# A change to a kernel

A Trainium2 kernel in raw Bass. Each change is traced through the code before it is run; then its result is given, and at the end why.

## The inputs

From the reference program:

~~~python
D_MODEL = 4096
BATCH = 1
SEQ = 256
DEPTH = 1
HEAD_DIM = 128
Q_BLOCK = 128
SUPER_LEN = 1024
ROPE_THETA = 10000.0
NORM_EPS = 1e-6
SB_HEADS = 4
DSA_HEADS = 4
DSA_KV_HEADS = 1
DSA_IDX_HEADS = 4
DSA_IDX_DIM = 64
DSA_TOPK = 256
NSA_HEADS = 4
NSA_KV_HEADS = 1
NSA_CMP_LEN = 32
NSA_CMP_STRIDE = 16
NSA_SLC_LEN = 32
NSA_N_SEL = 8
NSA_WINDOW = 512
NSA_FORCED_SCORE = 1e4
DIL_PATTERNS = ((128, 1), (512, 4), (2048, 16))
DIL_GROUPS = len(DIL_PATTERNS)
DIL_HEADS_PER_GROUP = 2
DIL_MAX_WINDOW = max(w for w, _ in DIL_PATTERNS)
N_BRANCHES = 4
GATE_RANK = 256
PEER_HEADS = 8
PEER_N_KEYS = 64
PEER_EXPERTS = PEER_N_KEYS ** 2
PEER_KEY_DIM = 128
PEER_TOPK = 16
SB_W = SB_HEADS * HEAD_DIM
DSA_Q_W = DSA_HEADS * HEAD_DIM
DSA_KV_W = DSA_KV_HEADS * HEAD_DIM
DSA_IQ_W = DSA_IDX_HEADS * DSA_IDX_DIM
NSA_Q_W = NSA_HEADS * HEAD_DIM
NSA_KV_W = NSA_KV_HEADS * HEAD_DIM
DIL_Q_W = DIL_GROUPS * DIL_HEADS_PER_GROUP * HEAD_DIM
DIL_KV_W = DIL_HEADS_PER_GROUP * HEAD_DIM
def setup_inputs(seed: int = 0) -> dict:
    key = jax.random.key(seed)
    ks = jax.random.split(key, 16)
    def nrm(k, shape, scale):
        return jax.random.normal(k, shape, jnp.float32) * scale
    return {
        'x': nrm(ks[0], (BATCH, SEQ, D_MODEL), 1.0),
        'norm_mix': 1.0 + nrm(ks[1], (DEPTH, D_MODEL), 0.02),
        'w_in': nrm(ks[2], (DEPTH, D_MODEL, IN_WIDTH), D_MODEL ** -0.5),
        'qk_gain': 1.0 + nrm(ks[3], (DEPTH, N_QK_GAINS, HEAD_DIM), 0.02),
        'nsa_pe': nrm(ks[4], (DEPTH, 2, NSA_CMP_LEN, HEAD_DIM), 0.1),
        'nsa_w1': nrm(ks[5], (DEPTH, 2, NSA_CMP_LEN, HEAD_DIM, HEAD_DIM), (NSA_CMP_LEN * HEAD_DIM) ** -0.5),
        'nsa_w2': nrm(ks[6], (DEPTH, 2, HEAD_DIM, HEAD_DIM), HEAD_DIM ** -0.5),
        'gate_down': nrm(ks[7], (DEPTH, D_MODEL, GATE_RANK), D_MODEL ** -0.5),
        'gate_up': nrm(ks[8], (DEPTH, N_BRANCHES, GATE_RANK, D_MODEL), GATE_RANK ** -0.5),
        'w_branch': nrm(ks[9], (DEPTH, BRANCH_WIDTH, D_MODEL), SB_W ** -0.5),
        'w_out': nrm(ks[10], (DEPTH, D_MODEL, D_MODEL), D_MODEL ** -0.5),
        'norm_ffn': 1.0 + nrm(ks[11], (DEPTH, D_MODEL), 0.02),
        'peer_wq': nrm(ks[12], (DEPTH, D_MODEL, PEER_HEADS * PEER_KEY_DIM), D_MODEL ** -0.5),
        'peer_subkeys': nrm(ks[13], (DEPTH, PEER_HEADS, 2, PEER_N_KEYS, PEER_KEY_DIM // 2), (PEER_KEY_DIM // 2) ** -0.5),
        'peer_u': nrm(ks[14], (DEPTH, PEER_EXPERTS, D_MODEL), D_MODEL ** -0.5),
        'peer_v': nrm(ks[15], (DEPTH, PEER_EXPERTS, D_MODEL), (PEER_HEADS * PEER_TOPK) ** -0.5),
    }
def setup_inputs(seed=0):
    import zlib
    import numpy as np
    out = dict(_drawn_inputs(seed))
    spreads = {}
    factors = {'norm_mix': 3.2, 'qk_gain': 8.0, 'nsa_pe': 3.708, 'norm_ffn': 23.199}
    for name, (base, spread) in spreads.items():
        noise = np.random.default_rng([zlib.crc32(name.encode()), seed]).standard_normal(out[name].shape)
        drawn = base * np.exp(spread * noise) if base else spread * noise
        out[name] = __import__('jax').numpy.asarray(drawn.astype(out[name].dtype))
    for name, factor in factors.items():
        out[name] = (out[name] * factor).astype(out[name].dtype)
    return out
~~~

## The kernel

This version passes the check below. Parts that the changes do not touch are left out, as marked.

~~~python
import numpy as np
import concourse.bass as bass
from concourse import mybir
F32 = mybir.dt.float32
F32R = mybir.dt.float32r
BF16 = mybir.dt.bfloat16
U32 = mybir.dt.uint32
ALU = mybir.AluOpType
ACT = mybir.ActivationFunctionType
AX = mybir.AxisListType.X
P = 128
S = 256
NT = S // P
D = 4096
KT = D // P
HD = 128
# ... lines 17 to 26 left out
NCOL = 5456
# ... lines 28 to 32 left out
def in_cols(g):
    return slice(max(FIRST + 512 * (g - 1), 0), FIRST + 512 * g)
# ... lines 35 to 42 left out
RING = 4
LEAD = RING - 1
# ... lines 45 to 63 left out
NCMP = (S - 32) // 16 + 1
PH, PK = 8, 16
KB = 1024
NX2 = 24
# ... lines 68 to 94 stand in the diff
ROW_WIDTHS = ((0, 1, 16), (1, 2, 8), (3, 4, 4), (7, 8, 2), (15, 1, 1))
NPAIR = sum(n * w for _, n, w in ROW_WIDTHS)
UNITS = 4
# ... lines 98 to 102 left out
SCATTER_AT = PICKS_TURN + LEAD + 2
ROUND_AT = {SCATTER_AT + n + n // 11: n for n in range(ROUNDS)}
PUT_END = max(ROUND_AT) + LEAD + 1
# ... lines 106 to 120 left out
def build(nc, io):
# ... lines 122 to 124 left out
    MG0 = RG0 + 12 * RING * KB
    CN0 = MG0 + 32 * KB
    def at(name, shape, dt, off):
        return nc.alloc_sbuf_tensor_at(name, shape, dt, offset=off)
    cursor = [CN0]
    def const(name, shape, dt=F32):
        t = at(name, shape, dt, cursor[0])
        cursor[0] += (int(np.prod(shape[1:])) * 4 + 31) // 32 * 32
        assert cursor[0] <= nc.sbuf_usable_end, name
        return t
    xt_hi = at("xt_hi", [P, KT, S], F32R, XT0)
    xt_lo = at("xt_lo", [P, KT, S], F32R, XT0 + 32 * KB)
    w_raw = at("w_raw", [P, RING, 1024], F32, RG0)
    w_hi = at("w_hi", [P, RING, 1024], F32R, RG0 + 4 * RING * KB)
# ... lines 139 to 145 stand in the diff
    probs_of = [at(f"probs{h}", [P, 6, (h + 1) * P], F32, MG0 + 16 * KB) for h in range(NT)]
    probs_t = at("probs_t", [P, 2, 4, P], F32, MG0 + 22 * KB)
    sel_mask = at("sel_mask", [P, NT, S], F32, MG0 + 26 * KB)
    idx_tmp = at("idx_tmp", [P, S], F32, MG0 + 28 * KB)
    idx_sum = at("idx_sum", [P, S], F32, MG0 + 29 * KB)
    rope_tmp = at("rope_tmp", [P, 8 * HD], F32, MG0 + 28 * KB)
# ... lines 152 to 155 left out
    PJ0 = cursor[0]
    proj = const("proj", [P, NT, NCOL])
    row = NCOL * 4
    def over(name, shape, col):
        first = PJ0 + col * 4 // 512 * 512
        second = PJ0 + (row + col * 4 + (0 if col else 511)) // 512 * 512
        return at(name + "_hi", shape, F32R, first), at(name + "_lo", shape, F32R, second)
    warm = at("warm", [P, 5 * P], BF16, PJ0)
    ot = {b: over("ot_" + b, [P, NT, MIX_K[b], P], OUT_COL[b]) for b in MERGE}
# ... lines 165 to 170 stand in the diff
    gains = const("gains", [P, 8, HD])
    cmp_mask = const("cmp_mask", [P, NT, NCMP])
    pe_t = const("pe_t", [P, 2, 32])
# ... lines 174 to 179 stand in the diff
    kt_cmp = at("kt_cmp", [P, NCMP], F32, MG0 + 7 * KB + 512)
    stick_z = [at(f"stick_z{u}", [P, 2, STICK_W], F32, XT0 + (8 + 12 * u) * KB) for u in range(2)]
    stick_e = [at(f"stick_e{u}", [P, 2, STICK_W], F32, XT0 + (12 + 12 * u) * KB) for u in range(2)]
# ... lines 183 to 185 left out
    x2_hi = at("x2_hi", [P, NX2, S], F32R, PJ0)
    x2_lo = at("x2_lo", [P, NX2, S], F32R, PJ0 + NX2 * KB)
    x3_hi = at("x3_hi", [P, KT - NX2, S], F32R, XT0 + 40 * KB)
    x3_lo = at("x3_lo", [P, KT - NX2, S], F32R, XT0 + 48 * KB)
    cursor[0] = PJ0 + 2 * NX2 * KB
# ... lines 191 to 230 left out
    def piece(n, parts=P):
        used[0] += n
        return small[0:parts, used[0] - n:used[0]]
# ... lines 234 to 238 left out
    nsa_gate, top8, k_ms, k_rstd = piece(24), piece(8), piece(1, NCMP), piece(1, NCMP)
    soft_den, soft_inv = piece(16), piece(16)
    acc = nc.alloc_psum_tensor("acc", [P, 2, NT, 512], F32)
    side = nc.alloc_psum_tensor("side", [P, 4, 512], F32)
    def sems(*names):
        return [nc.alloc_semaphore(n) for n in names]
    raw_loaded = sems(*(f"raw_loaded{i}" for i in range(RING)))
    hi_ready, lo_ready, chunk_used = sems("hi_ready", "lo_ready", "chunk_used")
    warm_ready, = sems("warm_ready")
# ... lines 248 to 255 stand in the diff
    squares_done, rstd_ready, half_ready = sems("squares_done", "rstd_ready", "half_ready")
    head_ms_done, head_rstd_done, heads_ready = sems("head_ms_done", "head_rstd_done", "heads_ready")
    turned, turned_copied = sems("turned", "turned_copied")
    z_turned, z_hi_done, z_lo_done = sems("z_turned", "z_hi_done", "z_lo_done")
    index_ready, index_read, nsa_gate_ready = sems("index_ready", "index_read", "nsa_gate_ready")
    scores_ready, row_max_ready, exp_ready = sems("scores_ready", "row_max_ready", "exp_ready")
    probs_ready, probs_turned, probs_copied = sems("probs_ready", "probs_turned", "probs_copied")
    pv_done, out_hi_done, out_lo_done = sems("pv_done", "out_hi_done", "out_lo_done")
    cmp_blocks, cmp_hidden, cmp_act, cmp_out = sems("cmp_blocks", "cmp_hidden", "cmp_act", "cmp_out")
    cmp_square, cmp_rstd, cmp_normed, cmp_turned, cmp_ready = sems(
        "cmp_square", "cmp_rstd", "cmp_normed", "cmp_turned", "cmp_ready")
    stick_scores, stick_soft, stick_masked = sems("stick_scores", "stick_soft", "stick_masked")
    stick_sums, stick_arg, stick_exp, stick_weights = sems("stick_sums", "stick_arg", "stick_exp", "stick_weights")
    stick_out, stick_hi, stick_lo = sems("stick_out", "stick_hi", "stick_lo")
    gate_used, pq_turned, pq_copied = sems("gate_used", "pq_turned", "pq_copied")
    key_scores, picks_shifted, picks_exp = sems("key_scores", "picks_shifted", "picks_exp")
    picks_ready, picks_turned, picks_copied = sems("picks_ready", "picks_turned", "picks_copied")
    act_copied, = sems("act_copied")
    act_blocked, act_stored, act_moved = sems("act_blocked", "act_stored", "act_moved")
    row_copied, row_blocked, row_stored, row_moved = sems("row_copied", "row_blocked", "row_stored", "row_moved")
    branch_half, term_half = sems("branch_half", "term_half")
    last_half, last_added, last_stored = sems("last_half", "last_added", "last_stored")
    gates_hi = nc.alloc_semaphore("gates_hi")
    h_stored, h_loaded, gates_put = sems("h_stored", "h_loaded", "gates_put")
    hot_c_ready, hot_q_ready, scattered = sems("hot_c_ready", "hot_q_ready", "scattered")
    wmat_ready, wmat_hi, wmat_lo = sems("wmat_ready", "wmat_hi", "wmat_lo")
    dve_chain, act_chain, pool_chain = sems("dve_chain", "act_chain", "pool_chain")
    def chain(eng, own):
        count = [0]
        def then(instruction):
            count[0] += 1
            instruction.then_inc(own, 1)
            eng.wait_ge(own, count[0])
# ... lines 289 to 293 left out
    def flat(ap):
        return ap.rearrange("p a b -> p (a b)")
    def by_block(tile):
        return tile.rearrange("p (h a j) -> p h a j", h=NT, a=4)
    def h_tile(k):
        if k < NX2:
            return x2_hi[:, k, :], x2_lo[:, k, :]
# ... lines 301 to 306 stand in the diff
            eng.wait_ge(bank_free[(group - 1) % 2], (group - 1) // 2 + 1)
    def mix_place(slot):
# ... lines 309 to 314 left out
    MIX_OUT = {mix_end(b, n) + LEAD: (b, n) for b in MERGE for n in range(GRP)}
    GATE_OUT = {MIX_CH[b] + n * (1 + MIX_K[b] // 2) + LEAD: (b, n) for b in MERGE for n in range(GRP)}
    OUT_OUT = {CH_OUT + (n + 1) * CPG + LEAD: n for n in range(GRP)}
    XT_TURN, ROW_HI = {}, {}
    for n in range(GRP):
        for j in range(2):
            XT_TURN[mix_end("a", n) + LEAD + 2 + j] = 2 * n + j
            at_slot = {NX2 // 4: CH_WQ + LEAD, GRP - 1: CH_WQ + 11}.get(n, CH_OUT + (n + 1) * CPG + LEAD + 9)
            ROW_HI[at_slot + j] = 2 * GRP + 2 * n + j
    BLOCK = LEAD + 1
    MOVE_OUT = (BLOCK + 2, BLOCK + 3)
    MOVE_IN = BLOCK + 5
    with nc.Block() as block:
        @block.sync
        def _(sp):
            def load(src, slot, width, used_by=None):
                if used_by is not None:
                    sp.wait_ge(lo_ready, used_by)
                sp.dma_start(w_raw[:, slot, 0:width], src).then_inc(raw_loaded[slot], 16)
            def load_xt(c):
# ... lines 335 to 341 stand in the diff
            def load_in(chunk, g, slot, used_by=None):
                if used_by is not None:
                    sp.wait_ge(lo_ready, used_by)
                into = w_raw[:, slot, 0:2 * in_width(g)].rearrange("p (j n) -> p j n", j=2)
                end = FIRST + SKEW * g
                if g:
                    sp.dma_start(into[:, :, 0:512 - end], in_tile(chunk - CPG, slice(end - SKEW, W1C)))\
                        .then_inc(raw_loaded[slot], 16)
                sp.dma_start(into[:, :, in_width(g) - end:], in_tile(chunk, slice(0, end)))\
# ... lines 351 to 355 left out
            for c in range(CPG, 3 * CPG):
                load_in(c, c // CPG, c % RING, c - RING + 1)
                if 0 <= c - CPG - CONST_AT < len(constants):
                    name, t, loaded = constants[c - CPG - CONST_AT]
                    sp.dma_start(t[:], io[name]).then_inc(loaded, 16)
            for g in range(3, NG1):
# ... lines 362 to 367 stand in the diff
                         g * RING + (CH_MIX + c - RING + 1))
            for h in range(NT):
                sp.wait_ge(last_added, h + 1)
                sp.dma_start(io["out"][:, h, (GRP - 1) * 512:GRP * 512],
                             h_rows[:, h, (GRP - 1) * 512:GRP * 512]).then_inc(last_stored, 16)
            sp.wait_ge(last_stored, 16 * NT)
        @block.tensor
        def _(pe):
            def products(parity, chunk, slot, lhs, k0, width, first, last):
# ... lines 377 to 405 left out
            def warm_up():
                pe.wait_ge(warm_ready, 1)
# ... lines 408 to 434 left out
            def bank(parity, uses):
                if not (isinstance(uses, int) and uses == 0):
                    pe.wait_ge(bank_free[parity], uses)
            def turn(n):
                s, b, br, blocks = TURNS[n]
                if br == "i":
                    pe.wait_ge(ident_loaded, 32)
# ... lines 442 to 446 left out
                else:
                    pe.wait_ge(heads_ready, "bcd".index(br) * NT + NT)
# ... lines 449 to 473 left out
            def index_scores(h):
# ... lines 475 to 477 left out
                q, nk = feat["i"], (h + 1) * P
                for i in range(4):
# ... lines 480 to 497 stand in the diff
                    mm = pe.matmul(side[0:NCMP, 2, 128 * (w + 1):128 * (w + 2)], cmp_h[:, w, :], cmp_w2[:, w, :],
                                   start=True, stop=True)
                mm.then_inc(cmp_out, 1)
            def cmp_turn():
                pe.wait_ge(cmp_normed, 1)
                pe.transpose(side[:, 2, 64:64 + NCMP], k_cmp[:], ident[0:NCMP, 0:NCMP]).then_inc(cmp_turned, 1)
# ... lines 504 to 626 left out
            def scatter(n):
# ... lines 628 to 631 left out
                for t in range(HOT):
                    pe.matmul(side[:, n % 2, t * 64:(t + 1) * 64], hot_c[n % 3][:, t, :],
                              flat(hot_q[:, n % 3, t, 0:2]), start=True, stop=False)
# ... lines 635 to 637 left out
            def between(s):
                for n, t in enumerate(TURNS):
                    if t[0] == s:
                        turn(n)
                if s == Z_TURN:
# ... lines 643 to 651 stand in the diff
                    cmp_turn()
                for i, at_slot in enumerate(PASS_AT):
                    if s == at_slot:
# ... lines 655 to 659 left out
                if s in STICK_Z:
                    stick_z_scores(STICK_Z.index(s))
                if s in STICK_SUM:
                    stick_cumulate(STICK_SUM.index(s))
# ... lines 664 to 744 left out
        def _(act):
            then = chain(act, act_chain)
            act.dma_start(g_mix[:], io["g_mix"]).then_inc(g_mix_loaded, 16)
            act.dma_start(xt_raw[:, 0:2, :], io["xt"][:, 0:2, :]).then_inc(xt_loaded[0], 16)
            nc.scalar.preload_act_table(ACT.Sigmoid)
            def hi(chunk, slot, width, m4):
# ... lines 751 to 753 left out
                nc.scalar.activation(w_hi[:, slot, 0:width], w_raw[:, slot, 0:width], ACT.Copy).then_inc(hi_ready, 1)
            def squares(i, ms):
                h, half = i // 2, slice((i % 2) * 2048, (i % 2) * 2048 + 2048)
                if ms is ms_x:
                    act.wait_ge(rows_loaded[i], 16)
                    out = rows[:, h, half]
                else:
                    evacuated(act, GN_WQ - 1)
                    if i > 1:
                        act.wait_ge(squares_done, 4 + i - 1)
                    out = square[:, half]
                nc.scalar.activation(out, rows[:, h, half], ACT.Square, accum_out=ms[:, i:i + 1])\
                    .then_inc(squares_done, 1)
# ... lines 767 to 772 stand in the diff
                e.then_inc(bank_free[g % 2], 1)
# ... lines 774 to 779 stand in the diff
            def z_hi():
                act.wait_ge(z_turned, 1)
                nc.scalar.activation(zt[0][:].rearrange("p a b c -> p (a b c)"), side[:, 2, :], ACT.Copy)\
# ... lines 783 to 802 stand in the diff
                probs = probs_of[h]
                act.wait_ge(row_max_ready, i + 1)
# ... lines 805 to 809 left out
            def copy_probs(i):
                br, h, part = PASSES[i]
                heads = 2 if br == "d" else 4
# ... lines 813 to 818 stand in the diff
                    for s in range(h + 1):
                        e = nc.scalar.activation(flat(probs_t[:, s, 0:heads, :]), side[:, s, 0:heads * P], ACT.Copy)
                e.then_inc(probs_copied, 1)
            def out_hi(i):
                br, h, part = PASSES[i]
                act.wait_ge(pv_done, i + 1)
                nc.scalar.activation(flat(ot[br][0][:, h]), side[:, 3, 0:MIX_K[br] * P], ACT.Copy)\
                    .then_inc(out_hi_done, 1)
            def stick_flat(t):
                return flat(t[:])
# ... lines 829 to 846 left out
            def gates(s, b, n):
                before = MERGE.index(b) * GRP + n
                act.wait_ge(chunk_used, s - LEAD + 1)
# ... lines 850 to 853 left out
                e.then_inc(bank_free[1], 1)
# ... lines 855 to 902 left out
            def queries(n):
# ... lines 904 to 909 left out
                e.then_inc(bank_free[gn % 2], 1)
# ... lines 911 to 914 left out
            def copy_keys(n):
                act.wait_ge(key_scores, n + 1)
                for h in range(NT):
                    nc.scalar.activation(key_s[:, h, 4 * n:4 * n + 4].rearrange("p a b c -> p (a b c)"),
                                         side[:, 2 * n + h, :], ACT.Copy).then_inc(act_copied, 1)
# ... lines 920 to 923 left out
            def put_act(g):
# ... lines 925 to 931 left out
                e.then_inc(bank_free[(GN_U + g) % 2], 1)
# ... lines 933 to 942 left out
            def between(s):
                if s in ROWS_AT:
# ... lines 945 to 947 left out
                    act.dma_start(rows[:, i // 2, part], io["x"][:, i // 2, part]).then_inc(rows_loaded[i], 16)
                for at_slots, ms in ((SQUARES_X, ms_x), (SQUARES_H, ms_h)):
                    if s in at_slots:
                        squares(at_slots.index(s), ms)
                if s == FIRST_OUT:
                    evacuate_in(0)
                if s % CPG == LEAD and 2 <= s // CPG <= NG1:
                    evacuate_in(s // CPG - 1)
                for n, t in enumerate(TURNS):
                    if s == t[0] + LEAD:
                        copy_turned(n)
                if s == Z_TURN + LEAD:
                    z_hi()
# ... lines 961 to 968 stand in the diff
                        exponentials(i)
                    if s == at_slot + 8:
# ... lines 971 to 973 left out
                if s in STICK_ABS:
                    stick_scale(STICK_ABS.index(s))
                if s in STICK_EXPS:
                    stick_exps(STICK_EXPS.index(s))
                if s in STICK_EXP:
                    stick_soft_exp(STICK_EXP.index(s))
# ... lines 980 to 1014 left out
            act.wait_ge(g_mix_loaded, 16)
# ... lines 1016 to 1027 left out
        def _(dve):
            then = chain(dve, dve_chain)
            def lo(chunk, slot, width):
                dve.wait_ge(hi_ready, chunk + 1)
                nc.vector.tensor_tensor(w_lo[:, slot, 0:width], w_raw[:, slot, 0:width],
                                        w_hi[:, slot, 0:width].bitcast(F32), ALU.subtract).then_inc(lo_ready, 1)
# ... lines 1034 to 1036 left out
            def norm_piece(br, i):
                c0, roped_n, normed, spans = HEADS[br]
                h = i % 2 if i < 4 else (i - 4) // 2
                n = "bcd".index(br) * NT + h
                ms, rstd = head_ms[br, h][:, 0:normed], head_rstd[br, h][:, 0:normed]
                heads = proj[:, h, c0:c0 + normed * HD].rearrange("p (a b) -> p a b", b=HD)
# ... lines 1043 to 1049 stand in the diff
                    then(nc.vector.tensor_tensor(tmp, heads, heads, ALU.mult))
                    nc.vector.tensor_reduce(ms, tmp, AX, ALU.add).then_inc(head_ms_done, 1)
                elif i < 4:
# ... lines 1053 to 1056 left out
                    for a, b, g in spans:
                        e = nc.vector.tensor_tensor(heads[:, a:b, :], heads[:, a:b, :],
                                                    gains[:, g, :].unsqueeze(1).broadcast_to([P, b - a, HD]), ALU.mult)
                    then(e)
                else:
# ... lines 1062 to 1068 left out
                    else:
# ... lines 1070 to 1072 left out
                        nc.vector.tensor_tensor(roped, roped, tmp, ALU.add).then_inc(heads_ready, 1)
# ... lines 1074 to 1086 left out
            def select(h, last):
# ... lines 1088 to 1092 left out
                if last:
                    then(nc.vector.tensor_scalar(one, total, -2e38, NEG, ALU.is_gt, ALU.mult))
                    then(nc.vector.tensor_tensor(sel_mask[:, h, 0:nk], one, causal[:, h, 0:nk], ALU.min))
            def compressed_blocks():
                dve.wait_ge(turned_copied, 4)
                for w in range(2):
                    src = feat["b"][:, 5 + w, :].rearrange("p (n l) -> p l n", l=16)
                    for a in range(2):
# ... lines 1101 to 1107 stand in the diff
                then(nc.vector.tensor_tensor(k_sq[:], k_cmp[:], k_cmp[:], ALU.mult))
                nc.vector.tensor_reduce(k_ms, k_sq[:], AX, ALU.add).then_inc(cmp_square, 1)
            def cmp_norm():
                dve.wait_ge(cmp_rstd, 1)
                nc.vector.scalar_tensor_tensor(out=k_cmp[:], in0=k_cmp[:], scalar=k_rstd, in1=gains[0:NCMP, 3, :],
                                               op0=ALU.mult, op1=ALU.mult).then_inc(cmp_normed, 1)
            def cmp_copy():
                dve.wait_ge(cmp_turned, 1)
                nc.vector.tensor_copy(v_cmp[:], side[0:NCMP, 2, 256:384])
                nc.vector.tensor_copy(kt_cmp[:], side[:, 2, 64:64 + NCMP]).then_inc(cmp_ready, 1)
            def mask_scores(i):
                br, h, part = PASSES[i]
                nk = key_count(br, h, part)
                probs = probs_of[h]
                heads = 2 if br == "d" else 4
                dve.wait_ge(scores_ready, i + 1)
# ... lines 1124 to 1129 stand in the diff
                            out=probs[:, 3 * s:3 * s + 3, :], in0=banks[:, 3 * s:3 * s + 3, 0:nk],
                            scalar=SCALE, in1=dil[:, h, :, 0:nk], op0=ALU.mult, op1=ALU.add)
                    then(e)
                    then(nc.vector.tensor_reduce(row_max[:, 0:2], probs[:].rearrange("p (s g) k -> p s (g k)", g=3),
                                                 AX, ALU.max))
                else:
                    src = side[:, 0:2, :].rearrange("p a (b c) -> p (a b) c", c=S)[:, :, 0:nk]
                    mask = sel_mask[:, h, 0:nk] if br == "b" else cmp_mask[:, h, :] if part == 0 else causal[:, h, 0:nk]
                    p = probs[:, 0:4, 0:nk]
                    then(nc.vector.scalar_tensor_tensor(
                        out=p, in0=src, scalar=SCALE, in1=mask.unsqueeze(1).broadcast_to([P, 4, nk]),
                        op0=ALU.mult, op1=ALU.add))
# ... lines 1142 to 1168 left out
            def out_lo(i):
# ... lines 1170 to 1172 left out
                nc.vector.tensor_tensor(flat(ot[br][1][:, h]), side[:, 3, 0:MIX_K[br] * P],
                                        flat(ot[br][0][:, h]).bitcast(F32), ALU.subtract).then_inc(out_lo_done, 1)
# ... lines 1175 to 1182 left out
            def stick_mask(u):
                dve.wait_ge(stick_soft, u + 1)
                dve.wait_ge(stick_loaded, 48)
                sp = heads2(stick_l[u])
                then(nc.vector.scalar_tensor_tensor(out=sp, in0=heads2(stick_z[u]), scalar=0.0, in1=sp,
                                                    op0=ALU.max, op1=ALU.add))
                nc.vector.tensor_tensor(sp, sp, strict2, ALU.mult).then_inc(stick_masked, 1)
# ... lines 1190 to 1205 left out
            def merge(s, b, n):
# ... lines 1207 to 1209 left out
                dve.wait_ge(bank_free[1], GN_MIX // 2 + before + 1)
                for h in range(NT):
                    if h == 0:
                        dve.wait_ge(branch_half, before + 1)
                    else:
                        dve.wait_ge(chunk_used, s - LEAD + 1)
                    dst = rows[:, h, n * 512:(n + 1) * 512] if b == MERGE[0] else gate[:, n % 2, h, :]
                    nc.vector.tensor_tensor(dst, acc[:, 0, h, :], gate[:, n % 2, h, :], ALU.mult)\
                        .then_inc(term_half if h == 0 else bank_free[0], 1)
                dve.wait_ge(bank_free[0], (GN_MIX + 1) // 2 + before + 1)
# ... lines 1220 to 1247 left out
            def block_act(n):
                gn = GN_U + n
                dve.wait_ge(bank_free[gn % 2], gn // 2 + 1)
# ... lines 1251 to 1254 left out
            def add_rows(g, ch0, parity, rows=rows):
# ... lines 1256 to 1259 left out
                e.then_inc(bank_free[parity], 1)
# ... lines 1261 to 1405 left out
            def add_gates(n):
                dve.wait_ge(gates_hi, n + 1)
                w = wmat[:, :, n * HOT:(n + 1) * HOT]
                nc.vector.tensor_tensor(w, put_part(n, 1), w, ALU.add).then_inc(gates_put, 1)
# ... lines 1410 to 1416 left out
            def wmat_lo_part(q):
# ... lines 1418 to 1422 left out
                nc.vector.tensor_tensor(flat(xt_lo[:, 2 * q:2 * q + 2, :]), flat(wmat[:, 2 * q:2 * q + 2, :]),
                                        flat(xt_hi[:, 2 * q:2 * q + 2, :]).bitcast(F32), ALU.subtract)\
                    .then_inc(wmat_lo, 1)
            def between(s):
                for br, at_slot in NORM_AT.items():
# ... lines 1428 to 1430 left out
                for h, at_slot in enumerate(INDEX_READ):
                    if s == at_slot:
# ... lines 1433 to 1440 stand in the diff
                    cmp_norm()
                if s == CMP_OUT + LEAD + 6:
                    cmp_copy()
                if s == Z_TURN + LEAD + 1:
                    z_lo()
                for i, at_slot in enumerate(PASS_AT):
# ... lines 1447 to 1471 left out
                if s in OUT_OUT:
                    if OUT_OUT[s] == 0:
                        dve.wait_ge(x_loaded, 16)
# ... lines 1475 to 1481 left out
                if s == PICKS_TURN + LEAD + 1:
# ... lines 1483 to 1485 left out
                if s - LEAD - 1 in ROUND_AT:
                    add_gates(ROUND_AT[s - LEAD - 1])
# ... lines 1488 to 1490 left out
                    wmat_lo_part(WMAT_LO_AT[s])
                if s == CH_V + CPG + LEAD:
                    dve.wait_ge(h_loaded, 16)
                    add_rows(0, CH_V, GN_V % 2, h_rows)
            nc.vector.memset(warm[:], 0.0).then_inc(warm_ready, 1)
            nc.vector.memset(half_exp, -0.5).then_inc(half_ready, 1)
            dve.wait_ge(g_mix_loaded, 16)
            for s in range(CH_V + 2 * CPG):
                if s < CPG:
                    for k in (2 * s, 2 * s + 1):
                        dve.wait_ge(xt_hi_done, k + 1)
                        nc.vector.scalar_tensor_tensor(
                            out=xt_lo[:, k, :], in0=xt_raw[:, k, :], scalar=g_mix[:, k:k + 1],
                            in1=xt_hi[:, k, :].bitcast(F32), op0=ALU.mult, op1=ALU.subtract).then_inc(xt_lo_done, 1)
# ... lines 1505 to 1511 left out
            for h in range(NT):
# ... lines 1513 to 1517 left out
                nc.vector.tensor_tensor(dst, acc[:, (GN_V + GRP - 1) % 2, h, :], dst, ALU.add).then_inc(last_added, 1)
        @block.gpsimd
        def _(pool):
# ... lines 1521 to 1525 left out
            def row_rstd(rstd, ms, squares):
                pool.wait_ge(squares_done, squares)
# ... lines 1528 to 1530 left out
            def branch_rstd(br):
                for h in range(NT):
                    pool.wait_ge(head_ms_done, "bcd".index(br) * NT + h + 1)
# ... lines 1534 to 1540 left out
            rsqrt_mean(k_rstd, k_ms, HD, NCMP).then_inc(cmp_rstd, 1)
            branch_rstd("d")
            pool.wait_ge(chunk_used, CH_MIX)
            for s in range(NT):
                pool.dma_start(strict[:, s * S:S + s * P], io["strict"][:, s, s * P:S]).then_inc(stick_loaded, 16)
            pool.dma_start(tri[:], io["tri"]).then_inc(stick_loaded, 16)
            pool.wait_ge(gate_used, len(MERGE) * GRP)
            pool.dma_start(iotas[:], io["iotas"]).then_inc(iotas_loaded, 16)
            pool.wait_ge(xt_turned, KT // 2)
            pool.dma_start(rows[:], io["x"]).then_inc(x_loaded, 16)
            pool.wait_ge(chunk_used, CH_WQ)
            pool.dma_start(subkeys[:], io["subkeys"]).then_inc(subkeys_loaded, 16)
            row_rstd(rstd_h, ms_h, 8)
            evacuated(pool, GN_WQ - 1)
            for h in range(NT):
                pool.wait_ge(chunk_used, CH_WQ + CPG * (h + 1))
                pool.dma_start(io["h"][:, h, :], rows[:, h, :]).then_inc(h_stored, 16)
            pool.wait_ge(chunk_used, CH_V)
            pool.wait_ge(h_stored, 32)
            pool.dma_start(h_rows[:], io["h"]).then_inc(h_loaded, 16)
            pool.wait_ge(h_loaded, 16)
            for n in range(GRP - 1):
                pool.wait_ge(bank_free[(GN_V + n) % 2], (GN_V + n) // 2 + 1)
# ... lines 1564 to 1570 left out
def kernel(x, norm_mix, w_in, qk_gain, nsa_pe, nsa_w1, nsa_w2, gate_down, gate_up, w_branch, w_out,
# ... lines 1572 to 1587 left out
    parts = []
    for b in (1, 2, 3, 0):
        gu, w = tiles(arr["gate_up"][0, b], 512), tiles(wb[b], 512)
        parts.append(np.concatenate([gu, w], axis=1).reshape(-1, P, 1024))
    parts.append(tiles(arr["w_out"][0], 512).reshape(-1, P, 1024))
    parts.append(tiles(arr["peer_wq"][0], 512).reshape(-1, P, 1024))
    order = lambda w: w.reshape(64, 32, 2, D).transpose(1, 2, 0, 3).reshape(D, D)
# ... lines 1595 to 1604 left out
    dil = np.stack([keep((d >= 0) & (d <= w) & (d % r == 0)) for w, r in ((128, 1), (512, 4), (2048, 16))], axis=1)
    inv = f(10000.0) ** (-np.arange(0, HD, 2, dtype=f) / f(HD))
    ang = (t.astype(f)[:, None] * inv[None, :]).astype(f)
    rope = np.stack([by_tile(np.cos(ang)), by_tile(np.sin(ang)), by_tile(-np.sin(ang))], axis=1)
# ... lines 1609 to 1623 left out
        "causal": by_tile(keep(d >= 0)),
        "dil": by_tile(dil),
# ... lines 1626 to 1632 left out
    io, maps = {}, {}
    for n, a in host.items():
        io[n] = nc.dram_tensor("in_" + n, a.shape, F32, kind="ExternalInput").ap()
        maps["in_" + n] = a
    out = nc.dram_tensor("out_h", (1, S, D), F32, kind="ExternalOutput").ap()
    io["h"] = nc.dram_tensor("h_rows_d", (P, NT, D), F32, kind="Internal").ap()
# ... lines 1639 to 1643 left out
~~~

## The check

Each version is built for the chip and then run in the instruction-level simulator with its race detector on. The run must end, and the outputs must be finite and agree with the reference within bounds. A version can fail by a data race, a semaphore race, a deadlock, NaN or inf, wrong values, a read of memory that it has not written, or a refusal by the build. The simulator fills memory that was never written with NaN and refuses most reads of bytes that still belong to an earlier tile.

## Change 1, to the kernel above

~~~diff
--- before.py
+++ after.py
@@ -68,27 +68,30 @@
 HOT = 8
 ROUNDS = S // HOT
 B_READY, C_READY, D_READY, A_READY = 51, 83, 131, 179
-NORM_AT = {"b": 52, "c": 85, "d": 132}
+NORM_AT = {"b": 52, "c": 91, "d": 132}
 NORM_STEP = {"b": 1, "c": 2, "d": 2}
 TURNS = [(52, 0, "i", (0, 1)), (53, 1, "i", (2, 3)), (54, 2, "i", (4,)),
          (61, 2, "b", (5, 6)), (62, 3, "b", (0, 1)), (64, 2, "b", (2, 3)), (65, 3, "b", (4,)),
-         (98, 3, "c", (0, 1)), (100, 2, "c", (2, 3)), (101, 3, "c", (4, 5)),
+         (104, 3, "c", (0, 1)), (106, 2, "c", (2, 3)), (107, 3, "c", (4, 5)),
          (144, 2, "d", (0, 1)), (146, 2, "d", (2, 3)), (148, 2, "d", (4, 5)), (150, 2, "d", (6, 7)),
          (182, 0, "a", (0, 1)), (183, 1, "a", (2, 3)), (184, 2, "a", (4, 5)), (185, 3, "a", (6, 7))]
 Z_TURN = 152
 INDEX_AT = (57, 64)
-INDEX_READ = (61, 68)
-CMP_HID = (70, 75, 80, 85)
-CMP_LOAD = (60, 75, 80, 85)
-CMP_OUT = 89
+INDEX_READ = (61, 70)
+CMP_PART = (0, 1, 2, 3, 4, 5, 6, 7, 14, 15, 12, 13, 8, 9, 10, 11)
+CMP_LOAD = {29: "a", 31: "b", 34: "c", 46: "d"}
+CMP_SPLIT = [33 + 2 * k if k < 8 else 72 + 2 * (k - 8) for k in range(16)]
+CMP_B = 66
+CMP_HID = (69, 70, 83, 91)
+CMP_OUT = 95
 PASSES = [("b", 0, 0), ("b", 1, 0),
           ("c", 0, 1), ("c", 0, 2), ("c", 0, 0), ("c", 1, 1), ("c", 1, 2), ("c", 1, 0),
           ("d", 0, 0), ("d", 1, 0)]
-PASS_AT = (75, 82, 104, 111, 118, 125, 132, 139, 157, 165)
+PASS_AT = (75, 82, 110, 117, 124, 131, 138, 145, 157, 165)
 STICK_Z, STICK_SUM, STICK_V = (189, 205), (201, 218), (213, 225)
 STICK_ABS, STICK_EXP, STICK_LN, STICK_EXPS, STICK_HI = (192, 208), (195, 210), (198, 213), (210, 222), (216, 228)
 STICK_MASK, STICK_ARG, STICK_W_AT, STICK_LO = (200, 215), (204, 221), (212, 224), (218, 229)
-CONST_AT = 12
+CONST_AT = 22
 WARM = 13
 ROWS_AT, SQUARES_X, FIRST_OUT = (16, 18, 20, 22), (19, 21, 23, 25), 28
 SQUARES_H = (CH_WQ + 5, CH_WQ + 8, CH_WQ + 10, CH_WQ + 13)
@@ -139,7 +142,6 @@
     w_lo = at("w_lo", [P, RING, 1024], F32R, RG0 + 8 * RING * KB)
     xt_raw = at("xt_raw", [P, KT, S], F32, MG0)
     rows = at("rows", [P, NT, D], F32, MG0)
-    cmp_w1 = at("cmp_w1", [P, 16, P], F32, MG0)
     feat = {"c": at("feat_c", [P, 6, S], F32, MG0), "b": at("feat_b", [P, 7, S], F32, MG0 + 8 * KB),
             "d": at("feat_d", [P, 8, S], F32, MG0 + 8 * KB), "a": at("feat_a", [P, 8, S], F32, XT0),
             "i": at("idx_t", [64, 5, S], F32, MG0 + 16 * KB)}
@@ -165,6 +167,7 @@
     zt = over("zt", [P, NT, 2, P], D_Q + 512)
     tail0 = cursor[0]
     causal = const("causal", [P, NT, S])
+    cmp_bp = at("cmp_bp", [P, 2, 32, 3, NCMP], BF16, cursor[0])
     dil = const("dil", [P, NT, 3, S])
     gate = at("gate", [P, 2, NT, 512], F32, tail0)
     rope = const("rope", [P, 3, NT, 64])
@@ -174,6 +177,16 @@
     cmp_w2 = const("cmp_w2", [P, 2, P])
     cmp_b = const("cmp_b", [P, 2, 32, NCMP])
     cmp_h = const("cmp_h", [P, 2, NCMP])
+    def cmp_at(i):
+        if i >= 14:
+            return PJ0 + (i - 14) * row + in_cols(4).start * 4
+        return MG0 + 2 * KB * (i + (4 if 4 <= i < 8 else -8 if 8 <= i < 12 else -1 if i >= 12 else 0))
+    cmp_in = {i: at(f"cmp_in{i}", [P, 4 * n, P], F32, cmp_at(i))
+              for i, n in ((0, 4), (4, 4), (12, 2), (14, 1), (15, 1), (8, 4))}
+    cmp_raw = [cmp_in[f][:, 4 * (i - f):4 * (i - f) + 4, :] for i in range(16)
+               for f in (max(f for f in cmp_in if f <= i),)]
+    cmp_pc = [at(f"cmp_pc{i}", [P, 3, 4, P], BF16, PJ0 + i // 4 * row + in_cols(5).start * 4 + i % 4 * 3 * KB)
+              for i in range(8)]
     k_cmp = at("k_cmp", [NCMP, HD], F32, MG0 + 6 * KB)
     v_cmp = at("v_cmp", [NCMP, HD], F32, MG0 + 6 * KB + 512)
     k_sq = at("k_sq", [NCMP, HD], F32, MG0 + 7 * KB)
@@ -248,8 +261,10 @@
     bank_free = sems("bank_free0", "bank_free1")
     xt_loaded = sems(*(f"xt_loaded{i}" for i in range(CPG)))
     rows_loaded = sems(*(f"rows_loaded{i}" for i in range(2 * NT)))
-    g_mix_loaded, ident_loaded, attn_loaded, x_loaded, cmp_loaded = sems(
-        "g_mix_loaded", "ident_loaded", "attn_loaded", "x_loaded", "cmp_loaded")
+    g_mix_loaded, ident_loaded, attn_loaded, x_loaded, dil_loaded = sems(
+        "g_mix_loaded", "ident_loaded", "attn_loaded", "x_loaded", "dil_loaded")
+    cmp_loaded = {n: nc.alloc_semaphore("cmp_loaded_" + n) for n in "abcd"}
+    cmp_p1, cmp_r1, cmp_p2, cmp_split, cmp_summed = sems("cmp_p1", "cmp_r1", "cmp_p2", "cmp_split", "cmp_summed")
     stick_loaded, subkeys_loaded, iotas_loaded, stored = sems(
         "stick_loaded", "subkeys_loaded", "iotas_loaded", "stored")
     xt_hi_done, xt_lo_done, xt_turned = sems("xt_hi_done", "xt_lo_done", "xt_turned")
@@ -301,6 +316,8 @@
         return x3_hi[:, k - NX2, :], x3_lo[:, k - NX2, :]
     def row_part(q, j):
         return row_t[:, :, q % 2, j].rearrange("p a h j -> p h a j")
+    def cmp_sums(w):
+        return side[:, 2, 384 * w:384 * w + 5 * NCMP]
     def evacuated(eng, group):
         eng.wait_ge(bank_free[group % 2], group // 2 + 1)
         if group:
@@ -335,7 +352,7 @@
                 sp.dma_start(xt_raw[:, 2 * c:2 * c + 2, :], io["xt"][:, 2 * c:2 * c + 2, :]).then_inc(xt_loaded[c], 16)
             constants = [("ident", ident, ident_loaded), ("g_ffn", g_ffn, ident_loaded)]
             constants += [(name, t, attn_loaded) for name, t in (
-                ("causal", causal), ("dil", dil), ("rope", rope), ("gains", gains),
+                ("causal", causal), ("rope", rope), ("gains", gains),
                 ("cmp_mask", cmp_mask), ("pe_t", pe_t), ("cmp_w2", cmp_w2))]
             def in_tile(chunk, cols):
                 return io["w_in"][bass.ds(chunk, 1)].rearrange("a p (j n) -> (a p) j n", j=2)[:, :, cols]
@@ -362,6 +379,9 @@
                 with sp.Fori(g * CPG // RING, (g + 1) * CPG // RING) as m:
                     for c in range(RING):
                         load_in(m * RING + c, g, c, m * RING + (c - RING + 1))
+                if g == 6:
+                    sp.wait_ge(cmp_hidden, 4)
+                    sp.dma_start(dil[:], io["dil"]).then_inc(dil_loaded, 16)
             with sp.Fori(0, (CH_END - CH_MIX) // RING) as g:
                 for c in range(RING):
                     load(io["stream"][bass.ds(g * RING + c, 1)].rearrange("a p n -> (a p) n"), c, 1024,
@@ -480,18 +500,19 @@
                     mm = pe.matmul(side[:, i // 2, (i % 2) * S:(i % 2) * S + nk],
                                    q[:, i, tile_rows(h)], q[:, 4, 0:nk], start=True, stop=True)
                 mm.then_inc(index_ready, 1)
-            def cmp_hidden_part(n, quarter):
-                w, half = n // 2, n % 2
-                if n == 0:
+            def cmp_hidden_part(q):
+                if q == 0:
                     pe.wait_ge(cmp_blocks, 1)
                     pe.wait_ge(turned_copied, 7)
-                pe.wait_ge(cmp_loaded, 16 * (n + 1))
-                for l in range(8 * quarter, 8 * quarter + 8):
-                    mm = pe.matmul(side[:, 2, w * 32:w * 32 + NCMP], cmp_w1[:, l, :],
-                                   cmp_b[:, w, half * 16 + l, :], start=(half == 0 and l == 0),
-                                   stop=(half == 1 and l == 15))
-                if quarter:
-                    mm.then_inc(cmp_hidden, 1)
+                pe.wait_ge(cmp_split, 4 * q + 4)
+                for k in range(4 * q, 4 * q + 4):
+                    w, l0 = CMP_PART[k] // 8, 4 * (CMP_PART[k] % 8)
+                    for l in range(4):
+                        for p in range(3):
+                            o = cmp_sums(w)[:, p * NCMP:(p + 3) * NCMP]
+                            mm = pe.matmul(o, cmp_pc[k % 8][:, p, l, :], flat(cmp_bp[:, w, l0 + l]),
+                                           start=(k % 8 == 0 and l == 0 and p == 0), stop=(k % 8 == 7 and l == 3))
+                mm.then_inc(cmp_hidden, 1)
             def cmp_second():
                 pe.wait_ge(cmp_act, 1)
                 for w in range(2):
@@ -643,9 +664,8 @@
                     turn_z()
                 if s in INDEX_AT:
                     index_scores(INDEX_AT.index(s))
-                for quarter in range(2):
-                    if s - quarter in CMP_HID:
-                        cmp_hidden_part(CMP_HID.index(s - quarter), quarter)
+                if s in CMP_HID:
+                    cmp_hidden_part(CMP_HID.index(s))
                 if s == CMP_OUT:
                     cmp_second()
                 if s == CMP_OUT + 6:
@@ -767,6 +787,10 @@
             def evacuate_in(g):
                 act.wait_ge(chunk_used, g * CPG + CPG)
                 act.wait_ge(rstd_ready, 1)
+                if g == 4:
+                    act.wait_ge(cmp_split, 10)
+                if g == 5:
+                    act.wait_ge(cmp_hidden, 4)
                 for h in range(NT):
                     e = nc.scalar.activation(proj[:, h, in_cols(g)], acc[:, g % 2, h, 0:in_width(g)],
                                              ACT.Copy, scale=rstd_x[:, h:h + 1])
@@ -774,6 +798,8 @@
             def copy_turned(n):
                 _, b, br, blocks = TURNS[n]
                 act.wait_ge(turned, n + 1)
+                if br == "b":
+                    act.wait_ge(cmp_split, 8)
                 parts, w = 64 if br == "i" else P, len(blocks) * S
                 nc.scalar.activation(flat(feat[br][0:parts, blocks[0]:blocks[-1] + 1, :]), side[0:parts, b, 0:w],
                                      ACT.Copy).then_inc(turned_copied, 1)
@@ -783,20 +809,31 @@
                     .then_inc(z_hi_done, 1)
             def nsa_gates():
                 evacuated(act, 2)
-                act.wait_ge(attn_loaded, 112)
+                act.wait_ge(attn_loaded, 96)
                 nc.scalar.activation(nsa_gate.rearrange("p (a b) -> p a b", b=12), proj[:, :, B_CG:B_CG + 12],
                                      ACT.Sigmoid).then_inc(nsa_gate_ready, 1)
             def load_cmp(n):
-                if n:
-                    act.wait_ge(cmp_hidden, n)
-                else:
-                    act.wait_ge(bank_free[0], 1)
-                act.dma_start(cmp_w1[:], io["cmp_w1"][n // 2][:, 16 * (n % 2):16 * (n % 2) + 16, :])\
-                    .then_inc(cmp_loaded, 16)
+                if n in "ab":
+                    act.wait_ge(squares_done, 4)
+                if n == "d":
+                    act.wait_ge(cmp_split, 4)
+                for first, parts in {"a": ((0, 4),), "b": ((4, 4),), "c": ((12, 2), (14, 1), (15, 1)), "d": ((8, 4),)}[n]:
+                    l0 = 4 * (first % 8)
+                    act.dma_start(cmp_in[first][:], io["cmp_w1"][first // 8][:, l0:l0 + 4 * parts, :])\
+                        .then_inc(cmp_loaded[n], 16)
+            def cmp_first(k):
+                part = CMP_PART[k]
+                act.wait_ge(cmp_loaded["aabbddcc"[part // 2]], 48 if part >= 12 else 16)
+                if k >= 8:
+                    act.wait_ge(cmp_hidden, 2)
+                nc.scalar.activation(flat(cmp_pc[k % 8][:, 0]), flat(cmp_raw[part]), ACT.Copy).then_inc(cmp_p1, 1)
+            def cmp_next(k):
+                act.wait_ge(cmp_r1, k + 1)
+                nc.scalar.activation(flat(cmp_pc[k % 8][:, 1]), flat(cmp_raw[CMP_PART[k]]), ACT.Copy)\
+                    .then_inc(cmp_p2, 1)
             def cmp_gelu():
-                act.wait_ge(cmp_hidden, 4)
-                nc.scalar.activation(cmp_h[:], side[:, 2, 0:64].rearrange("p (w n) -> p w n", n=32)[:, :, 0:NCMP],
-                                     ACT.Gelu_apprx_tanh).then_inc(cmp_act, 1)
+                act.wait_ge(cmp_summed, 1)
+                nc.scalar.activation(cmp_h[:], cmp_h[:], ACT.Gelu_apprx_tanh).then_inc(cmp_act, 1)
             def exponentials(i):
                 br, h, part = PASSES[i]
                 nk = key_count(br, h, part)
@@ -813,6 +850,8 @@
                 act.wait_ge(probs_turned, i + 1)
                 if i:
                     act.wait_ge(pv_done, i)
+                else:
+                    act.wait_ge(cmp_split, 12)
                 if (br, part) == ("c", 0):
                     e = nc.scalar.activation(flat(probs_t[0:NCMP, 0, :, :]), side[0:NCMP, 0, :], ACT.Copy)
                 else:
@@ -961,8 +1000,12 @@
                 if s == B_READY + 2:
                     nsa_gates()
                 if s in CMP_LOAD:
-                    load_cmp(CMP_LOAD.index(s))
-                if s == CMP_HID[-1] + 1 + LEAD:
+                    load_cmp(CMP_LOAD[s])
+                if s in CMP_SPLIT:
+                    cmp_first(CMP_SPLIT.index(s))
+                if s - 3 in CMP_SPLIT:
+                    cmp_next(CMP_SPLIT.index(s - 3))
+                if s == CMP_HID[-1] + LEAD + 1:
                     cmp_gelu()
                 for i, at_slot in enumerate(PASS_AT):
                     if s == at_slot + 4:
@@ -1043,7 +1086,7 @@
                 roped = proj[:, h, c0:c0 + roped_n * HD].rearrange("p (a b) -> p a b", b=HD)
                 if i < 2:
                     evacuated(dve, {"b": 2, "c": 4, "d": 7}[br])
-                    dve.wait_ge(attn_loaded, 112)
+                    dve.wait_ge(attn_loaded, 96)
                     tmp = rope_tmp[:, 0:normed * HD].rearrange("p (a b) -> p a b", b=HD)
                     if n:
                         dve.wait_ge(head_ms_done, n)
@@ -1101,7 +1144,28 @@
                         e = nc.vector.tensor_tensor(
                             cmp_b[:, w, a * 16:(a + 1) * 16, :], src[:, :, a:a + NCMP],
                             pe_t[:, w, a * 16:(a + 1) * 16].unsqueeze(2).broadcast_to([P, 16, NCMP]), ALU.add)
-                e.then_inc(cmp_blocks, 1)
+                then(e)
+            def split_blocks(p):
+                then(nc.vector.tensor_copy(cmp_bp[:, :, :, p], cmp_b[:]))
+                if p == 0:
+                    then(nc.vector.tensor_tensor(cmp_b[:], cmp_b[:], cmp_bp[:, :, :, p], ALU.subtract))
+                else:
+                    nc.vector.tensor_tensor(cmp_bp[:, :, :, 2], cmp_b[:], cmp_bp[:, :, :, p], ALU.subtract)\
+                        .then_inc(cmp_blocks, 1)
+            def cmp_rest(k):
+                dve.wait_ge(cmp_p1, k + 1)
+                raw = flat(cmp_raw[CMP_PART[k]])
+                nc.vector.tensor_tensor(raw, raw, flat(cmp_pc[k % 8][:, 0]), ALU.subtract).then_inc(cmp_r1, 1)
+            def cmp_last(k):
+                dve.wait_ge(cmp_p2, k + 1)
+                nc.vector.tensor_tensor(flat(cmp_pc[k % 8][:, 2]), flat(cmp_raw[CMP_PART[k]]),
+                                        flat(cmp_pc[k % 8][:, 1]), ALU.subtract).then_inc(cmp_split, 1)
+            def cmp_sum():
+                dve.wait_ge(cmp_hidden, 4)
+                for w in range(2):
+                    e = nc.vector.tensor_reduce(cmp_h[:, w, :], cmp_sums(w).rearrange("p (b n) -> p n b", n=NCMP),
+                                                AX, ALU.add)
+                e.then_inc(cmp_summed, 1)
             def cmp_squares():
                 dve.wait_ge(cmp_out, 1)
                 then(nc.vector.tensor_copy(k_cmp[:], side[0:NCMP, 2, 128:256]))
@@ -1124,6 +1188,7 @@
                 if i:
                     dve.wait_ge(probs_turned, i)
                 if br == "d":
+                    dve.wait_ge(dil_loaded, 16)
                     banks = side[:, 0:3, :].rearrange("p a (b c) -> p (a b) c", c=S)
                     for s in range(2):
                         e = nc.vector.scalar_tensor_tensor(
@@ -1433,8 +1498,16 @@
                         read_index(h)
                     if at_slot < s <= at_slot + 4:
                         select(h, s == at_slot + 4)
-                if s == INDEX_READ[0] + 6:
+                if s == CMP_B:
                     compressed_blocks()
+                if CMP_B < s <= CMP_B + 2:
+                    split_blocks(s - CMP_B - 1)
+                if s - 1 in CMP_SPLIT:
+                    cmp_rest(CMP_SPLIT.index(s - 1))
+                if s - 4 in CMP_SPLIT:
+                    cmp_last(CMP_SPLIT.index(s - 4))
+                if s == CMP_HID[-1] + LEAD:
+                    cmp_sum()
                 if s == CMP_OUT + LEAD:
                     cmp_squares()
                 if s == CMP_OUT + LEAD + 2:
~~~

### Trace

1. The diff in order.
 - Constants: NORM_AT["c"] goes 85→91, the "c" TURNS move by 6, INDEX_READ[1] goes 68→70. CMP_PART, CMP_SPLIT, CMP_B are new; CMP_LOAD, CMP_HID, CMP_OUT, PASS_AT and CONST_AT change.
 - `cmp_w1` at MG0 is removed.
 - `cmp_bp` (BF16, [P,2,32,3,NCMP]) is laid over `dil`.
 - `cmp_in`/`cmp_raw` (F32, over MG0 and proj) and `cmp_pc` (8 BF16 buffers over proj) are new.
 - Semaphores: `dil_loaded`, `cmp_loaded` a–d, cmp_p1, cmp_r1, cmp_p2, cmp_split, cmp_summed.
 - `cmp_sums(w)` is a view of side bank 2.
 - sync: `dil` leaves the early constants and loads after group 6.
 - tensor: `cmp_hidden_part(q)` uses bf16 pieces.
 - scalar: waits in evacuate_in, copy_turned and copy_probs; new load_cmp, cmp_first, cmp_next; gelu in place.
 - vector: split_blocks, cmp_rest, cmp_last, cmp_sum, and a `dil_loaded` wait.

2. Sizes. NCMP = (256-32)//16+1 = 15. `cmp_bp` is 2*32*3*15*2 = 5760 bytes per partition; `dil` is 2*3*256*4 = 6144. It fits. `gate` at tail0 takes 8 KiB = causal 2048 + dil 6144, and is used only in the merge phase. `cmp_sums(w)` is columns 384w..384w+75, so 0–75 and 384–459, inside the 512-column bank. A product p writes columns p*15 to (p+3)*15, ending at 75 for p=2. Five blocks result, hence `(b n) -> p n b` with n=15. `flat(cmp_bp[:, w, l0+l])` gets [P,3,15] and gives [P,45]. The shapes agree.

3. Accumulation flags. For w=0, k=0, l=0, p=0 has start=True: it clears bits for the whole bank 2 and writes columns 0–44. For p=1 it targets 15–59, start False: 15–44 have the bit set and add, 45–59 have it clear and overwrite. p=2 targets 30–74 likewise. The Trainium skill's PSUM page states exactly that per-column rule. For w=1, k=8 starts again, clearing the bank's bits, with w=0 complete: data survives. Does any other start in bank 2 overwrite columns 0–75 between? CMP_HID = (69,70,83,91); q=0,1 at 69,70 give w=0, q=2 at 83 and q=3 at 91 give w=1. Other users of side bank 2 between 69 and 95 must be listed.

4. Bank 2 users. TURNS at slots 61 and 64 use bank 2, before 69. INDEX_AT writes banks i//2, that is 0 and 1. PASSES at 75 and 82 are "b" passes: mask_scores reads `side[:, 0:2]`, copy_probs reads side[:, s] for s in 0..h, that is banks 0 and 1; out_hi reads bank 3. The "c" turns are at 104+, and "c" passes start at 110. The "i" turn at 54 is earlier. So bank 2 is free from 66 or so to 95. A start at k=8 while w=0 sums stay is harmless.
 Are stop flags an issue? With stop only on k%8==7, l==3 for every p: p=0 and p=1 with stop=True, then p=1 and p=2 follow with start False. On hardware `last_mm` has no effect. The last three matmuls each stop; whether the simulator refuses accumulation after a stop, the Trainium skill does not say; the flags only behave as 0x0. The earlier matmul p=0 with stop set covers 0–44, and p=1 still adds to 15–44. By the rule, the values are right.

5. PSUM end. `cmp_sum` waits cmp_hidden 4, reduces `p (b n) -> p n b` over X: 5 terms into cmp_h [P,15]. Sum of all 9 piece products: (wp, bp) lands in block wp+bp, 0 to 4. Correct total. DVE reads one PSUM input and writes SBUF fp32. cmp_second then waits cmp_act and writes bank 2 columns 128+; after gelu, after cmp_summed, so no collision with the reduce. Gelu reads cmp_h in place on scalar, after cmp_summed; cmp_act goes to PE. Does the wait cover both reduces? The second's increment on the in-order engine follows the first's completion, as in the engine FIFO. `cmp_h` slice partition 0. Good.

6. Schedule: who issues at which loop slot. PE at slot s calls between(s), scalar and vector at s do conversions of chunk s, so they run ahead of PE by LEAD or so; the PE's chunk s needs `lo_ready`. Slots on act with +LEAD indicate that scalar reaches s when PE is near s-3. Deadlock check by queue position: a wait on the scalar at slot s may depend on PE items at slot up to s-LEAD. cmp_sum at 91+3=94 waits PE item at 91: the w_raw ring lets act at slot 94 precede PE's 91; fine, PE 91 needs chunk 91 only. cmp_gelu at 95, cmp_second at PE 95 waits cmp_act from act slot 95. CMP_OUT+LEAD = 98 for cmp_squares. Original: gelu at 85+1+3 = 89 = CMP_OUT. Same relation.

7. CMP_SPLIT = 33,35,...,47 for k 0–7 and 72,74,...,86 for k 8–15. Scalar cmp_first at s, vector cmp_rest at s+1, scalar cmp_next at s+3, vector cmp_last at s+4. Final cmp_split for k=15 at vector slot 90; PE q=3 at slot 91 needs 16. q=2 needs 12: k=11 at 78, last at 82; PE slot 83. Q0 at 69 needs 4, q1 needs 8 (k=7 at 47, last at 51). cmp_first(k>=8) at scalar slot 72 waits cmp_hidden 2, PE slot 70: 72 < 70+LEAD = 73. Scalar at slot 72 waits for PE slot 70. PE at slot 70 requires chunks up to about 70 converted (hi at act slot 70, lo at vector slot 70). Scalar has done those before 72 and vector proceeds independently. PE slot 70 does between(70) either before or after chunk 70; neither needs chunk 72. Does vector slot ≤71 wait on scalar items of 72+? select at 71 is vector-local (INDEX_READ[1]=70). No cycle.

8. Semaphore values of evacuate_in. g=4: at s with s//CPG-1 = 4. CPG: D=4096, KT=32, two k per chunk, so CPG = 16 (`if s < CPG: for k in (2*s,2*s+1)`). s%16==3, s//16 in 2..: g=1 at 35, g=2 at 51, g=3 at 67, g=4 at 83, g=5 at 99, g=6 at 115. g=0 at FIRST_OUT 28. At 83 scalar waits cmp_split 10: k=9 at 74, cmp_last at vector 78. Good: cmp_raw parts for k=8,9 are CMP_PART[8:10] = 14,15, which sit at in_cols(4) columns. Matches. Part size is 4*128*4 = 2 KiB = 512 columns = in_cols(4) width. Good. At 99 scalar waits cmp_hidden 4, PE slot 91. Good. B_READY = 51, C_READY = 83, D_READY=131 agree.
 But group 5's cmp_pc: buffer i at PJ0 + i//4*row + in_cols(5).start*4 + i%4*3 KB: 12 KiB = 3072 columns, from in_cols(5).start. FIRST is unseen; with in_cols(g) = FIRST+512*(g-1).. and NCOL = 5456 over NG1 groups beyond, in_cols(5).start = FIRST+2048, plus 3072 = FIRST+5120. If NG1 is 11 groups, 5456 = FIRST+512*10 gives FIRST = 336, and 336+5120 = 5456 exactly. That fits the row. With i//4 = 1 the second row likewise ends at the end of proj. Evacuation of groups ≥5 waits cmp_hidden 4 first, in scalar order.

9. Is `proj` from columns FIRST+1536 up read or used by anything else before 99? `warm` at PJ0 spans 1280 bytes = columns 0–319, used at start; untouched. `norm_piece("b")` at 52 uses `evacuated(dve, 2)`: groups 0–2. "c" at 91 uses `evacuated` 4, set at scalar slot 83. "c" turns from 104: norm steps of 2 from 91. Previously 85→98, 13 apart; now 91→104, 13. Consistent; passes 104→110 likewise. nsa_gates at 53 reads B_CG columns after evacuated(2). `zt` and the `ot` of "c", "d" and "a" are later overlays; the `ot` of "b", written from scalar slot 85, lies below column FIRST+1536.

10. MG0 buffers. cmp_at: i=0 → MG0+0..8K (parts 0–3); i=4 → 2*(4+4)=16K..24K (parts 4–7); i=8 → 0..8K (parts 8–11); i=12 → 2*(11)=22K..26K (parts 12,13). xt_raw occupies MG0..32K; rows too. Load "a" at 29 and "b" at 31 wait squares_done 4: rows are last read by squares at slots 19–25, which write back `out = rows`. Also xt_raw used for s<16: by DVE xt_lo and act xt_hi. The x rows loads at 16+ already depend on those. Good.
 "c" at 34: parts 12,13 at 22–26K with no extra wait except the same-queue earlier wait on squares_done 4 (slots 29,31). "b" parts occupy 16–24K, i=12 occupies 22–26K: overlap at 22–24K, which is part 7 (16+6=22..24K)!

11. Check: i=4 offset = 2K*(4 + 4) = 16K, 4 parts of 2 KiB: part 4 16–18, 5 18–20, 6 20–22, 7 22–24. i=12 offset = 2K*(12-1) = 22K. Condition order: `4 if 4<=i<8 else -8 if 8<=i<12 else -1 if i>=12`. KB = 1024, and 2*KB*(11) = 22 KiB. So part 12 shares 22–24K with part 7? cmp_in[12] has 4*2=8 rows of 512 bytes = 4 KiB: [P,8,128] F32 = 4 KiB, parts 12 and 13, 22–26K. And cmp_in[4]: [P,16,128] F32 = 8 KiB, 16–24K. Overlap of part 7 with part 12 stands.

12. Timing of the overlap: load "b" issued at slot 31 and "c" at slot 34, both on the scalar queue with no wait on `cmp_loaded["b"]` between them. "b" writes 22–24K (part 7) on `cmp_loaded["b"]`; "c" writes part 12 there. load_cmp("c") has neither branch: `if n in "ab"` and `if n == "d"` are both false for "c". Does any earlier scalar wait before slot 34 cover "b"? cmp_first(0) at 33 waits cmp_loaded["a"] (CMP_PART[0]=0, "aabbddcc"[0]). Part 4's wait on "b" is at k=4, slot 41. So "b" and "c" write the same bytes unordered. Even if ordered, cmp_first(7) at slot 47 would read part 12's data.

13. Letter mapping check: "aabbddcc"[12//2=6] = 'c', 48 for parts 12–15: three DMAs, 48. "aabbddcc"[8//2] = 'd', 16. The mapping confirms "c" holds 12–15.

14. Does the offset arithmetic have another reading? `i + (X if ... else ...)` with parentheses covers the full conditional; for i=12 it is 12-1 = 11. For i=4 it is 8. Units are 2 KB each. Slots: a 0–3, b 8–11, c 11–12, d 0–3. Slot 11 is shared. The `-1` would suit if b ended at 10; it does not. feat_b is [P,7,256] at MG0+8K..15K, and idx_t at 16K..21K ([64,5,256]), so 8–15K belongs to feat_b, and `c` must survive until slot 76–86 past probs_of at 16–22K (b, h=0: 6*128*4 = 3 KiB; h=1: 6*256*4 = 6 KiB, 16–22K). 22K is the first byte after probs, and probs_t at 22K is guarded by `cmp_split, 12`. So the placement at 22K is intentional against probs, and the collision with part 7 is real.

15. Remaining places. "d" at 46 waits cmp_split 4 before overwriting 0–8K: sound. copy_turned "b" waits 8 for no stated overlap with feat_b, harmless (slot 64, vector slot 51). copy_turned "i" at slots 55 to 57 writes 16–21K on partitions 0–63, over parts 4–6, last read by vector cmp_last k=6 at 49+4... no; k=6 at 45, last at 49. Its scalar order is past cmp_next(7) at 50; cmp_split for k=7 is not waited on, but `turned` comes from PE slot 52, which needs vector's `lo_ready` from around slot 52, after 51.
 `dil` loads after group 6's issue, waiting cmp_hidden 4; sp's group 6 covers chunks 96–111, PE slot 91 precedes: no cycle. attn_loaded 96 = 6 constants. CONST_AT 22: 8 constants at chunks 38–45, below 48.

16. Weighing. The new access at fault is the "c" load of part 12 into MG0+22..24 KiB. It meets the "b" load's part 7 with no semaphore between two DMAs; the Trainium skill's DMA page says issue on one queue does not order two DMAs' writes. The "c" write also races with scalar and vector accesses to part 7 at slots 47–51. Wrong compressed-key weights would follow too, but the unordered write is met first, at slot 34. The forecast is a data race.

Verdict before the run: it fails with a data race (chance of passing: 5 in 100).

### Result

The version failed with a data race.

~~~text
RaceCondition: Single-core race (core 0)
WRITE(cmp_in12_97) without proper synchronization with prior op WRITE(cmp_in4_96) that updates cmp_loaded_b to 16, but this WRITE only waited on cmp_loaded_b >= 0. Both are SDMA packets (numbered per (queue, engine) ring, over the whole run, in the order their producers registered them): prior is packets on HWDGE queue of Activation (qActDynamicHW) engines 0,1,2,3,4,5,6,7,8,9,10,11,12,13,14,15 (#7 on engine 0); current is packets on HWDGE queue of Activation (qActDynamicHW) engines 0,1,2,3,4,5,6,7,8,9,10,11,12,13,14,15 (#8 on engine 0): same ring (engine 0), but no packet from #7 up to (not in [cut]
Prior Instruction I-11269 : ACT DMACopy wait:S[squares_done]>=4 out=[dt.float32@cmp_in4_96_set:[[2048, 128], [1, 2048]]] in=[dt.float32@in_cmp_w1_set+2048:[[4096, 128], [1, 2048]]] queue=qActDynamicHW mode=Copy oob_is_err=True cce_op=AluOpType.bypass single_packet=False ant_dge_precooked=True  update:S[cmp_loaded_b]+=16
Current Instruction I-11281 : ACT DMACopy out=[dt.float32@cmp_in12_97_set:[[1024, 128], [1, 1024]]] in=[dt.float32@in_cmp_w1_set+526336:[[4096, 128], [1, 1024]]] queue=qActDynamicHW mode=Copy oob_is_err=True cce_op=AluOpType.bypass single_packet=False ant_dge_precooked=True  update:S[cmp_loaded_c]+=16
~~~

## Trying a fix

Steps 11 and 12 found it: `cmp_in4_96` (I-11269) and `cmp_in12_97` (I-11281) share 22–24 KiB; the message is cut. The `4 if 4 <= i < 8` term is at fault. Parts 4–7 need 8–16 KiB, where `copy_turned` already waits `cmp_split` 8; that also clears `idx_t`.

~~~diff
--- before.py
+++ after.py
@@ -181,5 +181,5 @@
         if i >= 14:
             return PJ0 + (i - 14) * row + in_cols(4).start * 4
-        return MG0 + 2 * KB * (i + (4 if 4 <= i < 8 else -8 if 8 <= i < 12 else -1 if i >= 12 else 0))
+        return MG0 + 2 * KB * (i + (-8 if 8 <= i < 12 else -1 if i >= 12 else 0))
     cmp_in = {i: at(f"cmp_in{i}", [P, 4 * n, P], F32, cmp_at(i))
               for i, n in ((0, 4), (4, 4), (12, 2), (14, 1), (15, 1), (8, 4))}
~~~

The loads then occupy 0–8, 8–16 and 22–26 KiB, so the two DMAs share no bytes. `feat_b` at 8–15 KiB is written only after `cmp_split` reaches 8, and `idx_t` from 16 KiB meets no part. Nothing grows and no count changes. What remains is a left-out tensor near 15 KiB, or a second fault that the race hid in the flags of the `cmp_sums` matmuls. Both look less likely than a pass. Chance of passing: 85 in 100.

The patched version stopped with an error in the simulator.

~~~text
RuntimeError: I-2079: start=False matmul into side accumulates into some of its elements and overwrites others (their has_written bits differ): an earlier matmul of the group wrote a different footprint
~~~

### A second try, on top of the first

The data race is gone, and a fault that it hid now shows. In `cmp_hidden_part`, the `start=True` matmul with `p` = 0 clears the bits of `side` bank 2 and sets those of columns 0–44. The next, with `p` = 1, targets columns 15–59: 15–44 accumulate and 45–59 overwrite, the mixture that I-2079 is refused for. The `o` line of the change brings it about. A repair needs one footprint for all matmuls of a group. `cmp_sum` adds every block anyway, so all three weight pieces may add into the same 45 columns: block `b` then holds the sum over `p`. `cmp_sums` shrinks to `3 * NCMP`, and the reduce infers three blocks. The same slip stands in `stop`, which also closes the group at `p` = 0 and 1; it needs `p == 2`.

~~~diff
--- before.py
+++ after.py
@@ -318,5 +318,5 @@
         return row_t[:, :, q % 2, j].rearrange("p a h j -> p h a j")
     def cmp_sums(w):
-        return side[:, 2, 384 * w:384 * w + 5 * NCMP]
+        return side[:, 2, 384 * w:384 * w + 3 * NCMP]
     def evacuated(eng, group):
         eng.wait_ge(bank_free[group % 2], group // 2 + 1)
@@ -510,7 +510,7 @@
                     for l in range(4):
                         for p in range(3):
-                            o = cmp_sums(w)[:, p * NCMP:(p + 3) * NCMP]
-                            mm = pe.matmul(o, cmp_pc[k % 8][:, p, l, :], flat(cmp_bp[:, w, l0 + l]),
-                                           start=(k % 8 == 0 and l == 0 and p == 0), stop=(k % 8 == 7 and l == 3))
+                            mm = pe.matmul(cmp_sums(w), cmp_pc[k % 8][:, p, l, :], flat(cmp_bp[:, w, l0 + l]),
+                                           start=(k % 8 == 0 and l == 0 and p == 0),
+                                           stop=(k % 8 == 7 and l == 3 and p == 2))
                 mm.then_inc(cmp_hidden, 1)
             def cmp_second():
~~~

Each group now has 96 matmuls on the same 45 columns: the first overwrites, the other 95 find their bits set and add. The start for `w` = 1 clears bits only after `w` = 0 is complete, and its data stays. All nine piece products still reach `cmp_h`. The new risk is rounding, since smaller products join larger sums in fp32 PSUM, which could tip a close selection; a further hidden fault is the other risk. Chance of passing: 80 in 100.

The patched version passed the check.

The run confirms that the two patches together pass; the version was not run on a chip. They cure both faults without added waits: parts 7 and 12 no longer share bytes, and each group keeps one footprint. Parts 0–3 and 8–11 still share 0–8 KiB, which the `cmp_split` 4 wait in `load_cmp` orders. Given up is the separate block for each sum of the two piece numbers: a block now holds products of all three weight pieces. "A repair needs one footprint for all matmuls of a group" is too strict: the message refuses a `start=False` matmul whose bits differ among its elements, so footprints may differ where each such matmul finds its bits all set or all clear. "The same slip stands in `stop`" is unproven: no run tested it alone, and by the PSUM page `last_mm` has no observable effect. No other printed place needs mending.

## Why change 1 failed

Two rules decide. From the DMA page: one queue does not order two DMAs' writes; the first one's completion semaphore, waited on before the second is issued, does. Before the change there was one `cmp_w1` buffer, and `load_cmp` waited for `cmp_hidden` `n` before each reload.

The second fault is one of written-bits. For the `cmp_sums` matmuls of this kernel, the simulator refuses a `start=False` one that finds the bits set under some of its elements and clear under others. Before the change every matmul of one `w` wrote the same `NCMP` columns, so its bits always agreed.

On a chip the two faults differ. The shared bytes would do harm: even with ordered writes, "c" overwrites part 7 before its split at slot 47 (not run). The mixed matmul would not by itself: the PSUM page has each element add or overwrite by its own bit, which is the sum that the change wanted (not run).

The trace in hindsight. The forecast was right, by the real cause: steps 10 to 12 found it, and step 14 checked the parenthesised offset. Recounted, one figure is false: step 14 says "c" must survive until slot 76–86, but its parts 12 to 15 are k = 8 to 11, split at slots 72 to 78 and last read by `cmp_last` at vector slot 82. The overlap does not depend on it. Step 8 rested on an unseen `FIRST` and group count, and steps 6 and 7 on ring behaviour in left-out lines.

Step 3 worked out the mixture of set and clear bits and judged it by the chip's rule alone; the first try's run showed that the check refuses it. So the trace had the facts of the second fault but named none. Step 4's doubt about `stop` stays open, since the patched version moved that flag in the same patch. Step 15's remark that the "b" wait in `copy_turned` guards no stated overlap fits the fault: in the patched version's layout parts 4–7 lie under `feat_b`, an overlap that this wait does cover.

To carry over. When a change packs several DMA targets by a computed offset, tabulate each buffer's start and end in bytes and compare every pair that is live at once. Where two overlap, look for waits, before the second load is issued, that cover the first load's completion and the last read of its data; sharing a queue is not enough. When matmuls accumulate into shifted columns, check as well that each `start=False` one finds its bits all set or all clear, since the check can refuse a mixture that a chip accepts, as it did here.
